# A change to a kernel

A Trainium2 kernel in raw Bass. Each change is traced through the code before it is run; then its result is given, and at the end why.

## The inputs

From the reference program:

~~~python
D_MODEL = 2048
BATCH = 1
SEQ = 256
DEPTH = 1
HEAD_DIM = 64
N_MIXERS = 4
HEADS_PER_MIXER = 8
GROUP_WIDTH = HEADS_PER_MIXER * HEAD_DIM
MIX_WIDTH = N_MIXERS * GROUP_WIDTH
N_HEADS_TOTAL = N_MIXERS * HEADS_PER_MIXER
SCALE = HEAD_DIM ** -0.5
REL_BUCKETS = 32
REL_MAX_DIST = 2048
DILATED_CONFIGS = ((128, 1), (512, 4), (2048, 16))
SWA_WINDOW = 128
SWA_KV_HEADS = 2
MOBA_BLOCK = 256
MOBA_TOPK = 3
NSA_KV_HEADS = 2
NSA_CMP_BLOCK = 32
NSA_CMP_STRIDE = 16
NSA_CMP_HIDDEN = 128
NSA_SLC_BLOCK = 64
NSA_SLC_TOPN = 16
NSA_WINDOW = 512
BAND_BLOCK = 128
QUERY_CHUNK = 64
N_EXPERTS = 16
N_EXPERT_GROUPS = 4
TOPK_GROUPS = 1
TOPK_EXPERTS = 2
D_EXPERT = 512
NORM_EPS = 1e-6
NEG_INF = -1e30
KV_B = SWA_KV_HEADS * HEAD_DIM
KV_D = NSA_KV_HEADS * HEAD_DIM
IN_COLS = sum(IN_SIZES)
D_HYENA = D_MODEL // 2
HYENA_GROUPS = 8
HYENA_ORDER = 2
HYENA_SHORT = 3
FILTER_EMB = 33
FILTER_ORDER = 64
FAST_DECAY = 0.3
SLOW_DECAY = 1.5
DECAY_TARGET = 1e-2
MOD_SHIFT = 0.0
N_DIR = 2
def setup_inputs(seed=0):
    out = dict(first_inputs(seed))
    for name, value in second_inputs(seed + 1).items():
        if name != "x":
            out[name + "_2"] = value
    return out
def setup_inputs(seed=0):
    import zlib
    import numpy as np
    out = dict(_drawn_inputs(seed))
    spreads = {}
    factors = {'norm1_g': 5.647, 'nsa_pe_k': 2.715, 'sinks': 8.0, 'mix_norm_g': 7.234, 'norm2_g': 4.425}
    for name, (base, spread) in spreads.items():
        noise = np.random.default_rng([zlib.crc32(name.encode()), seed]).standard_normal(out[name].shape)
        drawn = base * np.exp(spread * noise) if base else spread * noise
        out[name] = __import__('jax').numpy.asarray(drawn.astype(out[name].dtype))
    for name, factor in factors.items():
        out[name] = (out[name] * factor).astype(out[name].dtype)
    return out
~~~

## The kernel

This version passes the check below. Parts that the changes do not touch are left out, as marked.

~~~python
import math
from contextlib import ExitStack
import numpy as np
import concourse.bass as bass
from concourse import mybir
F32 = mybir.dt.float32
F32R = mybir.dt.float32r
ACT = mybir.ActivationFunctionType
ALU = mybir.AluOpType
AX = mybir.AxisListType.X
P = 128
T = 256
TH = T // P
D = 2048
DC = D // P
HD = 64
NH = 8
UNIT = 2048
HALF = UNIT // 2
ARENA = 14400
SLOTS = 4
SCALE = HD ** -0.5
EPS = 1e-6
NEG = -1e30
TINY = float(np.finfo(np.float32).tiny)
N_EXP = 16
N_CMP = 15
DF = 5632
CH = 1024
MAGIC = 1.5 * 2 ** 23
PI_IN = 3.1415925
TWO_PI = (6.28125, 0.0019350051879882812, 3.0199159819e-07)
# ... lines 33 to 38 stand in the diff
def late_at(kk):
    return (kk - LATE_FROM) % 5 if LATE_FROM <= kk < LATE_FROM + 5 * LATE_UNITS else None
LN_AT, SPATIAL_AT, GATED_AT = (0, 2, 3, 4), 13, 16
LAST_TURNS = {2: 10, 4: 11}
FORWARD_AT, INVERSE_AT = {1: 0, 5: 1, 12: 2, 16: 3}, {7: 0, 10: 1, 18: 2, 21: 3}
FILTERED_AT = {2: (0, 0), 3: (0, 1), 6: (1, 0), 7: (1, 1), 13: (2, 0), 14: (2, 1), 17: (3, 0), 18: (3, 1)}
GATE_AT = {8: (0, 0), 9: (0, 1), 11: (1, 0), 12: (1, 1), 19: (2, 0), 20: (2, 1), 22: (3, 0), 23: (3, 1)}
FLIP_AT, YHY_AT = 24, 27
FOURTH_HALVES, GAP_HALVES, GAP_ASIDES = 20, 8, 6
GAP_ASIDES_FROM = (23, 31, 47, 55)
def aside_table():
    counts = []
    for k in range(80):
        beside = 24 <= k < 32 or 48 <= k < 56 or 72 <= k < 80
        counts.append(0 if (k % 16 == 9 and not beside) or k in GAP_ASIDES_FROM else 1)
    counts[GAP_AT] += ASIDE_HALVES - FOURTH_HALVES - sum(counts)
    assert counts[GAP_AT] >= 0
    return counts
ASIDE = aside_table()
# ... lines 58 to 87 left out
    if p == N_EXP:
        return N_EXP - 1, 8 + u
    return (p, u) if u < 8 else (p - 1, u)
SPLIT = {"hyena": 0, "sgu_u": 24, "gate_hy": 32, "branch_hy": 48, "gate_sgu": 64}
BASE, UNITS = {}, 0
for _name, _n in PHASES:
    BASE[_name] = UNITS
    UNITS += _n
SIZE = dict(PHASES)
def across(n):
    if BASE["moe"] <= n < BASE["hyena"]:
        return moe_unit(n - BASE["moe"])[1] < 8
    return any(0 <= n - BASE[f"ffn_in{part}"] < SIZE[f"ffn_in{part}"] for part in range(3))
RING, RING_FROM, RING_TO = 6, BASE["moe"] + 56, BASE["moe"] + 176
RING_LESS = (RING_TO - RING_FROM) // SLOTS - (RING_TO - RING_FROM) // RING
def in_ring(n):
    return RING_FROM <= n < RING_TO
def slot_of(n):
    return (n - RING_FROM) % RING if in_ring(n) else n % SLOTS
# ... lines 107 to 114 stand in the diff
    m = n - RING_FROM
    return 2 * (n - RING + 2 - m % 2) if m >= RING else 2 * (n - SLOTS + 1) if m < SLOTS else 2 * (BASE["moe"] + 48)
COLS, NCOLS = {}, 0
for _name, _n in [("norm1", 16), ("norm2", 16), ("mixg", 16), ("normmix2", 16), ("normffn2", 16),
                  ("ada_b", 96), ("conv_w", 72), ("conv_b", 24), ("fb", 3), ("ffreq", 1), ("hyb", 16)]:
    COLS[_name] = NCOLS
    NCOLS += _n
TAB_ID, TAB_TRI, TAB_CADD, TAB_C01, NTAB = 0, 128, 144, 176, 208
def t5_buckets(dist):
    f = np.float32
    large = 16 + (np.log(np.maximum(dist, 1).astype(f) / f(16)) / f(math.log(2048 / 16)) * f(16)).astype(np.int32)
    return np.where(dist < 16, dist, np.minimum(large, 31))
def shape_tables():
    f = np.float32
    tab = np.zeros((P, NTAB), f)
    tab[:, TAB_ID:TAB_ID + P] = np.eye(P)
    tab[:, TAB_TRI:TAB_TRI + 16] = (np.arange(4)[None, :] < np.arange(4)[:, None]).reshape(1, 16)
    pos = np.arange(P)[:, None, None] + P * np.arange(TH)[None, :, None]
# ... lines 133 to 167 left out
    order = np.zeros((P, 384), f)
    order[:, 0:256] = np.arange(256)[None, :]
    order[:, 256:384] = np.arange(P)[:, None] < np.arange(P)[None, :]
    return dict(order=order, tab=tab, onehot=onehot, owner=owner, dft_k=dft_k, dft_z=dft_z, zt=zt, decay=decay)
class Chain:
    def __init__(self, engine, sem):
        self.engine, self.sem, self.n, self.off = engine, sem, 0, 0
    def __call__(self, instruction):
        self.n += 1
        instruction.then_inc(self.sem, 1)
        self.engine.wait_ge(self.sem, self.n + self.off)
    def enter(self, i, per):
        self.start, self.per, self.off = self.n, per, i * per
    def leave(self, times):
        assert self.n - self.start == self.per, (self.n - self.start, self.per)
        self.n, self.off = self.n + self.per * (times - 1), 0
def two_blocks(nc, d, out):
    with ExitStack() as ctx:
# ... lines 186 to 192 stand in the diff
            pass
        h_two = sb("h_two", [P, 2, DC, T], F32R)
        h_hi, h_lo = h_two[:, 0, :, :], h_two[:, 1, :, :]
        with nc.sbuf_tensor("under_r", [P, 2, 16 * T], F32) as under_r:
            pass
        r_two = sb("r_two", [P, 2, 16, T], F32R)
        r_hi, r_lo = r_two[:, 0, :, :], r_two[:, 1, :, :]
        n_hi = sb("n_hi", [P, DC, 24], F32R)
        n_lo = sb("n_lo", [P, DC, 24], F32R)
        cols = sb("cols", [P, NCOLS])
        tab = sb("tab", [P, NTAB])
        ones = sb("ones", [P, P])
        mod = sb("mod", [P, 6 * DC])
        gain = sb("gain", [P, DC])
        stat = sb("stat", [P, 160])
        gates = sb("gates", [P, TH, 24])
        comb = sb("comb", [P, TH, N_EXP])
        arena = sb("arena", [P, ARENA])
# ... lines 211 to 213 left out
            v = arena[0:parts, off:off + int(np.prod(shape))]
            if len(shape) == 2:
                v = v.rearrange("p (a b) -> p a b", a=shape[0])
            if len(shape) == 3:
                v = v.rearrange("p (a b c) -> p a b c", a=shape[0], b=shape[1])
            return v
        ident = tab[:, TAB_ID:TAB_ID + P]
        def col(name, n=1):
            return cols[:, COLS[name]:COLS[name] + n]
        qT2, toep2 = x[:, 0, :].rearrange("p (h t) -> p h t", h=8), x[:, 1, :].rearrange("p (h t) -> p h t", h=8)
        late_slot, late_c = at(4096, UNIT), at(6144, D)
        mod_sums, aside_sums = stat[:, 144:148], stat[:, 148:156]
        ps = ctx.enter_context(nc.psum_tensor("ps", [P, 8, 512], F32))
        brow = nc.dram_tensor("bias_rows", (32, 384), F32, kind="Internal").ap()
        kf_dram = nc.dram_tensor("filters", (4, P, 4 * 512), F32, kind="Internal").ap()
        sems = {}
        def sem(name):
            if name not in sems:
# ... lines 232 to 237 stand in the diff
        F_A, F_T, F_R, F_H = 1792, 2048, 2304, 2560
        F_SUM, F_DIFF = 12032, 12288
        F_KO0, F_TAPS, F_ABS, F_KO1 = 2816, 5376, 7424, 9472
        rn_all, bias_cols, bias_diag = stat[:, 12:28], stat[:, 136:140], at(13856, 4, P)
        F_RELB, F_ONEH, F_BOUT, F_HYB = F_KO1, F_KO1 + 32, F_KO1 + 416, F_KO1 + 1024
        c_row = under_r[:, 0, D:2 * D]
        c_fourth = x[:, 1, :]
        def aside_place(j):
            half, last = slice(j % 2 * HALF, (j % 2 + 1) * HALF), under_r[:, 1, D + HALF:2 * D]
            if j < ASIDE_HALVES - FOURTH_HALVES:
                return (under_r[:, 1, D:D + HALF], last, at(11936, HALF))[j % 3], c_row[:, half]
            return (under_h[:, 0, 0:HALF], last, under_h[:, 0, HALF:D])[j % 3], c_fourth[:, half]
        w4 = under_h[:, 0, 0:D].rearrange("p (b n) -> p b n", b=4)
        decay = under_h[:, 1, 0:2048].rearrange("p (b t n) -> p b t n", b=2, t=2)
        taps = [at(F_TAPS, 4, 512), under_r[:, 0, 0:D].rearrange("p (a n) -> p a n", a=4)]
        taps_abs = [at(F_ABS, 4, 512), under_r[:, 1, 0:D].rearrange("p (a n) -> p a n", a=4)]
        ko = [at(F_KO0, 4, 512), at(F_KO1, 4, 512)]
        qT, kT, v_a = at(0, 8, T), at(2048, 4, T), at(4096, TH, 512)
# ... lines 256 to 275 left out
        gp = BASE["mix_part"] // SLOTS
# ... lines 277 to 294 left out
        count_up, before = at(12864, T), at(13120, P)
# ... lines 296 to 311 left out
        kfs = [under_r[:, 0, b * UNIT:(b + 1) * UNIT].rearrange("p (a n) -> p a n", a=2) for b in range(2)]
# ... lines 313 to 320 left out
        def ring_unit(slot):
            return raw[:, slot, :] if slot < SLOTS else at(4096 + (slot - SLOTS) * UNIT, UNIT)
        def ring_pair(slot):
            return raw[:, slot:slot + 2, :].rearrange("p s n -> p (s n)") if slot < SLOTS else at(4096, 2 * UNIT)
        def halves(n, k, s, whole):
# ... lines 326 to 331 left out
            if not across(n):
                return raw[:, s, (k % 2) * HALF:(k % 2 + 1) * HALF], whole
            quarter = raw[:, s, :].rearrange("p (j c n) -> p c j n", j=4, c=4)
            return quarter[:, 2 * (k % 2):2 * (k % 2) + 2], whole.rearrange("p (c j n) -> p c j n", c=2, j=4)
        block = ctx.enter_context(nc.Block())
        def group_base(phase):
            return BASE[phase] // SLOTS
        def run_groups(engine, phase, body, per_iter=1, before=None, after=None, unrolled=False):
            gb, n = group_base(phase), SIZE[phase] // SLOTS // per_iter
# ... lines 341 to 344 left out
                    body(gb + per_iter * i, i, final and i == n - 1)
                return
            if body_n == 1:
                body(gb, 0, False)
            elif body_n > 1:
                with engine.Fori(0, body_n) as i:
                    if before:
                        before(i)
                    body(gb + per_iter * i, i, False)
                if after:
                    after(body_n)
            if final:
                if before:
                    before(0)
                body(gb + per_iter * (n - 1), n - 1, True)
                if after:
                    after(1)
        @block.sync
        def _(sp):
# ... lines 364 to 379 stand in the diff
                    for s in range(SLOTS):
                        sp.wait_ge(lo_ready, 8 * g + 2 * s - 6)
                        sp.dma_start(raw[:, s, :],
                                     sp_units[bass.ds(ADA_UNITS + 4 * g + s, 1)].rearrange("a p n -> (a p) n"))\
                            .then_inc(landed[s], 16)
            def weight(n):
                unit = n - BASE["mix_part"]
                if unit >= 0:
                    block_of, mixer = divmod(unit, 3) if unit < 12 else (unit - 12, 3)
                    unit = 4 * block_of + (0, 2, 1, 3)[mixer]
                sp.wait_ge(lo_ready, 2 * n - 6)
                sp.dma_start(raw[:, n % SLOTS, :], sp_units[ADA_UNITS + BASE["mix_part"] + unit]).then_inc(landed[n % SLOTS], 16)
            def aside(j):
                if j >= ASIDE_HALVES:
                    return
                if j >= 3:
                    sp.wait_ge(sem("aside_done"), j - 2)
                if j == ASIDE_HALVES - FOURTH_HALVES:
                    sp.wait_ge(half_done, 8 * gp)
                sp.dma_start(aside_place(j)[0], sp_units[FIRST_UNITS + j // 2][:, j % 2 * HALF:(j % 2 + 1) * HALF])\
# ... lines 400 to 403 left out
            sp.wait_ge(sem("kf_stored1"), 32)
# ... lines 405 to 431 left out
            sp.wait_ge(sem("routed"), 1)
            group = []
            for n in range(SIZE["moe"]):
                p, u = moe_unit(n)
                if p // 4 == len(group):
                    group.append(sp.value_load(route[0:1, p // 4:p // 4 + 1], min_val=0, max_val=3))
                unit = BASE["moe"] + n
                first = 48 * group[p // 4] + (ADA_UNITS + BASE["moe"] + 12 * (p % 4))
                if in_ring(unit) and u < 8:
                    if u % 2:
                        continue
                    sp.wait_ge(lo_ready, split_ahead(unit + 1))
                    eight = sp_units[bass.ds(first, 8)].rearrange("(j w) p n -> w p j n", w=2)[u // 4][:, :, u % 4 * 512:u % 4 * 512 + 1024]
                    place = ring_pair(slot_of(unit)).rearrange("p (j n) -> p j n", j=4)
                    for half in range(2):
                        sp.dma_start(place[:, 2 * half:2 * half + 2], eight[:, 2 * half:2 * half + 2])\
                            .then_inc(landed[slot_of(unit) + half], 16)
                    continue
                sp.wait_ge(lo_ready, split_ahead(unit))
                if in_ring(unit):
                    sp.dma_start(ring_unit(slot_of(unit)), sp_units[bass.ds(first + u, 1)].rearrange("a p n -> (a p) n"))\
                        .then_inc(landed[slot_of(unit)], 16)
                elif u < 8:
                    quarter = sp_units[bass.ds(first, 8)].rearrange("(j w) p n -> w p j n", w=2)[u // 4][:, :, u % 4 * 512:u % 4 * 512 + 512]
                    sp.dma_start(raw[:, n % SLOTS, :].rearrange("p (j n) -> p j n", j=4), quarter).then_inc(landed[n % SLOTS], 16)
                else:
                    sp.dma_start(raw[:, n % SLOTS, :], sp_units[bass.ds(first + u, 1)].rearrange("a p n -> (a p) n"))\
                        .then_inc(landed[n % SLOTS], 16)
            stream(group_base("hyena"), group_base("ffn_in0"))
            for part in range(3):
                for n in range(SIZE[f"ffn_in{part}"]):
                    unit = BASE[f"ffn_in{part}"] + n
                    first = ADA_UNITS + unit - n % 8
                    quarter = sp_units[first:first + 8].rearrange("(j w) p n -> w p j n", w=2)[n // 4 % 2][:, :, n % 4 * 512:n % 4 * 512 + 512]
                    sp.wait_ge(lo_ready, 2 * unit - 6)
                    sp.dma_start(raw[:, n % SLOTS, :].rearrange("p (j n) -> p j n", j=4), quarter).then_inc(landed[n % SLOTS], 16)
                stream(group_base(f"ffn_down{part}"), group_base(f"ffn_down{part}") + SIZE[f"ffn_down{part}"] // SLOTS)
            for n, (h, half) in enumerate(((1, 0), (0, 0), (1, 1), (0, 1))):
                cut = slice(half * HALF, (half + 1) * HALF)
                if n == 1:
                    sp.wait_ge(sem("norm_xa"), norm_count("y", "xa", 1))
                else:
                    sp.wait_ge(sem("y_ready"), max(n, 1))
                sp.dma_start(out[0, h * P:(h + 1) * P, cut], x[:, h, cut]).then_inc(sem("y_stored"), 16)
            sp.wait_ge(sem("y_stored"), 32 * TH)
        @block.gpsimd
        def _(pool):
            def load(name, *pairs):
                for dst, src in pairs:
                    pool.dma_start(dst, src).then_inc(sem(name), 16)
            load("ld_small", (cols[:, :], d["cols"]), (tab[:, :], d["tab"]))
            pool.memset(ones[:, :], 1.0).then_inc(sem("ones_set"), 1)
            load("ld_bias", (at(F_RELB, 32, parts=32), d["rel_bias"]), (arena[32:36, F_RELB:F_RELB + 32], d["owner"]),
# ... lines 485 to 487 left out
            load("ld_block", (w4[0:64], d["filt_w4"][:, :, 0:512].rearrange("b p n -> p b n")),
                 (w4[64:128], d["filt_w4"][:, :, 512:1024].rearrange("b p n -> p b n")),
                 (decay.rearrange("p b t n -> p b (t n)"), d["decay"][0:2].rearrange("b p n -> p b n")))
            load("ld_x", (x[:, :, :], x_rows))
            pool.wait_ge(sem("bias_rows_out"), 1)
            pool.dma_start(brow, at(F_BOUT, 384, parts=32)).then_inc(sem("brow_stored"), 16)
            pool.wait_ge(sem("brow_stored"), 16)
            for b in range(4):
                pool.wait_ge(sem("spectrum_out"), 4 * b + 4)
                pool.dma_start(kf_dram[b], ko[b % 2].rearrange("p a n -> p (a n)")).then_inc(sem(f"kf_stored{b % 2}"), 16)
            pool.wait_ge(sem("kf_stored0"), 32)
            pool.wait_ge(sem("kf_stored1"), 32)
            pool.wait_ge(sem("norm_lo"), norm_count("h1", "lo", 4))
            load("ld_narrow", (at(12960, DC, 24), d["w_gate_nsa"]))
            def toeplitz(m, toep):
                src = bass.AP(tensor=brow.tensor, offset=8 * m * 384 + 1, ap=[[1, P], [384, 8], [1, T]])
                load("ld_toep" if m in (0, 3) else "ld_toep2", (toep, src))
            def empty_halves(q):
                pool.memset(q[64:128, 0:8:2, :], 0.0).then_inc(sem("ones_set"), 1)
                pool.memset(q[0:64, 1:8:2, :], 0.0).then_inc(sem("ones_set"), 1)
            empty_halves(qT)
# ... lines 509 to 515 stand in the diff
            toeplitz(1, toep2)
            load("ld_cmp", (w1k, d["w1k"]))
            pool.wait_ge(sem("cmp_hidden"), 2)
            empty_halves(qT2)
            toeplitz(3, toep)
            pool.wait_ge(sem("aside_done"), ASIDE_HALVES)
            load("ld_router", (at(ro, DC, 16), d["router_w"]), (at(ro + 256, 16), d["router_bias"].partition_broadcast(P)))
            load("ld_x", (x[:, 1, :], x_rows[:, 1, :]))
            pool.wait_ge(sem("att_out"), 82)
            load("ld_x", (x[:, 0, :], x_rows[:, 0, :]))
            pool.wait_ge(sem("norm_lo"), norm_count("mixD", "lo", 1))
# ... lines 527 to 533 stand in the diff
                load(f"ld_kf{b % 2}", (kfs[b % 2].rearrange("p a n -> p (a n)"), kf_dram[b]))
            def backward(src, width):
                last = src[:, width - 1:width]
                return bass.AP(tensor=last.tensor, offset=last.offset, ap=[list(last.ap[0]), [-1, width]])
            for n in range(24):
                pool.wait_ge(sem("conv_out"), n + 1)
                if n >= 16:
                    pool.wait_ge(sem("seq_t"), (n - 16) // 2 + 1)
                low, high = cvT[:, n, 0:P], backward(cvT[:, n, P:T], P)
                if n < 16:
                    pool.tensor_tensor(fold[:, n % 16, 0:P], low, high, ALU.add)
                    pool.tensor_tensor(fold[:, n % 16, P:T], low, high, ALU.subtract).then_inc(sem("folded"), 1)
                else:
                    pool.tensor_copy(fold[:, n % 16, P:T], high).then_inc(sem("folded"), 1)
                if n == 1:
                    load("ld_dftz", (dft_fwd.rearrange("p a n -> p (a n)"), d["dft_z"][:, 0:512]),
                         (dft_inv.rearrange("p a n -> p (a n)"), d["dft_z"][:, 512:1024]))
                    load_filter(0)
                    load_filter(1)
# ... lines 553 to 572 left out
            gate_sums(1)
            filter_sums(2)
            filter_sums(3)
            gate_sums(2)
            gate_sums(3)
            pool.wait_ge(sem("gate_add"), 8)
            load("ld_sgu", (at(4096, CH), d["ln_g"].partition_broadcast(P)), (at(5120, CH), d["ln_b"].partition_broadcast(P)),
                 (wsT, d["w_s"]), (at(9216, 1024, parts=1), d["b_s"]))
            pool.wait_ge(sem("cols_added"), 2 + 8)
            load("ld_row", (row, d["norm_final_g"].partition_broadcast(P)))
        @block.scalar
        def _(act):
            fewer = {"landed": 0}
            def hi(g, k):
                s, static = (k // 2) % SLOTS, isinstance(g, int)
                n = 4 * g + k // 2 if static else -1
                if k % 2 == 0 and static:
                    act.wait_ge(landed[slot_of(n)], 16 * landing_of(n))
# ... lines 591 to 597 stand in the diff
                act.activation(dst, src, ACT.Copy).then_inc(hi_ready, 1)
            def load_mod(dst, j):
                act.wait_ge(ada_done, j)
                act.dma_start(dst, d["mod_units"][bass.ds(j - ADA_UNITS, 1)].rearrange("a p n -> (a p) n"))\
                    .then_inc(sem("mod_landed"), 16)
            def phase(name, step=None, per_iter=1, unrolled=False):
                fewer["landed"] = RING_LESS if BASE[name] >= RING_TO else 0
                def body(g, i, final):
                    for k in range(8 * per_iter):
                        if not (final and k + 3 >= 8 * per_iter):
                            hi(g, k + 3)
                        if step:
                            step(g, i, k)
                run_groups(act, name, body, per_iter, unrolled=unrolled)
            def done(g, k):
                act.wait_ge(half_done, 8 * g + (k + 1))
            def copy(dst, src):
                return act.activation(dst, src, ACT.Copy)
            act.dma_start(c_row, d["c_row"].partition_broadcast(P)).then_inc(sem("ld_c_front"), 16)
            act.dma_start(at(F_DFT, 1024), d["dft_k"]).then_inc(sem("ld_dft"), 16)
            act.wait_ge(sem("ld_c_front"), 16)
            act.activation(c_row, c_row, ACT.Silu).then_inc(sem("c_ready"), 1)
# ... lines 620 to 784 left out
            copy(c_fourth, c_row).then_inc(sem("c_moved"), 1)
# ... lines 786 to 863 left out
            sorted_pair(3)
            hi(gm, 2)
            sorted_hi(3)
            tile_of = []
            def hidden_hi(q):
                act.wait_ge(sem("hidden_t"), q + 1)
                if q < 4:
                    for t in range(TH):
                        ins = copy(r_hi[:, 0:4, t * P:(t + 1) * P], ps[:, 4 + t, :].rearrange("p (f n) -> p f n", f=4))
                else:
                    ins = copy(r_hi[:, 0:4, 0:P], ps[:, 2 * (q % 2), :].rearrange("p (f n) -> p f n", f=4))
                ins.then_inc(sem("hidden_hi"), 1)
            def expert_step(p, k, kk):
                if kk == 0:
                    act.wait_ge(sem("norm_lo"), norm_count("hs", "lo", 4))
                if kk == 4:
                    act.wait_ge(sem("routed"), 1)
                    tile_of.extend(act.value_load(route[0:1, 4 + s:5 + s], min_val=0, max_val=1) for s in range(3))
# ... lines 882 to 888 stand in the diff
                if k == 7:
                    done(gm, kk)
                    if p:
                        act.wait_ge(sem("hidden_pair"), p)
                    if p < 4:
                        act.activation(g_tok[:, :, :], ps[:, 0:2, :], ACT.Silu).then_inc(sem("hidden_silu"), 1)
                    else:
                        act.activation(g_tok[:, 0, :], ps[:, 2 * (p % 2), :], ACT.Silu).then_inc(sem("hidden_silu"), 1)
                if p in ROW_EXPERTS and k == 6:
                    q = ROW_EXPERTS.index(p)
                    act.wait_ge(sem("row_mm"), DC + 4 * q + 4)
                    copy(row[:, q * 512:(q + 1) * 512], ps[:, 3, :]).then_inc(sem("row_ready"), 1)
                if k == 18 and p % 4 == 3 and p < 15:
                    s = p // 4
                    act.wait_ge(half_done, 8 * gm + moe_at(p) + 16)
                    copy(hs_hi, h_hi[:, :, bass.ds(P * tile_of[s], P)]).then_inc(sem("hs_hi"), 1)
            def end_squares(cb):
                cut = slice(512 * cb, 512 * cb + 512)
# ... lines 907 to 1004 left out
            def merged_hi(g, i, k):
                act.wait_ge(sem("merged_f"), 8 * i + k + 5)
                copy(h_hi[:, bass.ds(8 * i + k, 1), :], mf[:, k % 2:k % 2 + 1, :]).then_inc(sem("merged_hi"), 1)
# ... lines 1008 to 1060 left out
        def _(dve):
            ch = Chain(dve, sem("dve_chain"))
            def lo(g, k):
                s = (k // 2) % SLOTS
# ... lines 1065 to 1112 left out
                    if c % 2 == 0:
                        dve.wait_ge(sem("norm_t"), norm_count(name, "t", c // 2 + 1))
                    src_ps = ps[:, TURN_BANKS.get(name, range(4))[c // 2 % 4], (c % 2) * T:(c % 2 + 1) * T]
                    if bias is None:
                        ins = dve.tensor_scalar(f[:, c, :], src_ps, gain[:, c:c + 1], None, ALU.mult)
                    else:
                        ins = dve.tensor_scalar(f[:, c, :], src_ps, gain[:, c:c + 1], bias[:, c:c + 1], ALU.mult, ALU.add)
                    if c % 4 == 3:
                        ins.then_inc(sem("norm_f"), 1)
                        dve.wait_ge(sem("norm_f"), norm_count(name, "f", c // 4 + 1))
                        if split and c >= 7:
                            low(c - 7)
                        if early and c == early_at:
                            early()
                if split:
                    low(tiles - 4)
            def modulation(first, count):
                for n in range(first, first + count):
# ... lines 1131 to 1138 stand in the diff
                        dve.tensor_tensor(mod[:, n - 3:n + 1], mod_sums, col("ada_b", 96)[:, n - 3:n + 1], ALU.add)\
                            .then_inc(mod_ready, 1)
            def aside(k):
                for j in range(sum(ASIDE[:k]), sum(ASIDE[:k + 1])):
                    aside_half(j)
            def aside_half(j):
                u, (slot, c) = FIRST_UNITS + j // 2, aside_place(j)
                if j == ASIDE_HALVES - FOURTH_HALVES:
                    dve.wait_ge(sem("c_moved"), 1)
                dve.wait_ge(sem(f"aside_landed{j % 3}"), 16 * (j // 3) + 16)
                dve.tensor_tensor_reduce(slot, slot, c, 1.0, 0.0, ALU.mult, ALU.add, aside_sums[:, j % 8:j % 8 + 1])\
                    .then_inc(sem("aside_done"), 1)
                if j % 8 == 7:
                    dve.wait_ge(sem("aside_done"), j + 1)
                    ch(dve.tensor_tensor(mod_sums, aside_sums[:, 0:8:2], aside_sums[:, 1:8:2], ALU.add))
                    dve.tensor_tensor(mod[:, u - 3:u + 1], mod_sums, col("ada_b", 96)[:, u - 3:u + 1], ALU.add)\
                        .then_inc(mod_ready, 1)
                    dve.wait_ge(mod_ready, u // 4 + 1)
            def late_modulation(i):
# ... lines 1158 to 1160 left out
                dve.tensor_tensor_reduce(late_slot, late_slot, late_c, 1.0, 0.0, ALU.mult, ALU.add, mod_sums[:, 0:1])\
                    .then_inc(ada_done, 1)
                dve.wait_ge(ada_done, n + 1)
                dve.tensor_tensor(mod[:, bass.ds(n, 1)], mod_sums[:, 0:1], cols[:, bass.ds(n + COLS["ada_b"], 1)], ALU.add)\
# ... lines 1165 to 1230 left out
            dve.sem_inc(ada_done, ADA_UNITS - FIRST_UNITS)
            dve.wait_ge(mod_ready, FIRST_UNITS // 4)
# ... lines 1233 to 1242 left out
            def scores(first, n, sink, out_of, bias, beside=None, partial=False):
                for t in range(n + 2):
                    a = first + t
                    if t < n:
# ... lines 1247 to 1251 left out
                        for col, (lo_k, width) in enumerate(((0, P), (P, T))):
                            s = ps[:, b, lo_k:lo_k + width]
                            last = bias[:, t % 8, width - 1:width]
                            back = bass.AP(tensor=last.tensor, offset=last.offset, ap=[list(last.ap[0]), [-1, width]])
# ... lines 1256 to 1300 left out
            mixer_unit("mixA", 16)
            phase("c_k")
            mixer_split(0, "mixA", 0)
            phase("c_v")
            dve.wait_ge(sem("ld_toep2"), 16)
            scores(8, 8, False, head_out, toep2, "b_q")
            mixer_unit("mixC", 32)
            phase("small", per_iter=2)
            dve.wait_ge(sem("ld_cmp"), 64)
            dve.wait_ge(sem("small_out"), 5)
            for n in range(2):
                for par in range(2):
                    for part in range(2):
                        src = smk[0:64, 1 + n, :, 16 * part:16 * part + 240].rearrange("p g (n b) -> p b g n", b=16)
                        dst = blocks[64 * par:64 * par + 64, n, 240 * part:240 * part + 240]\
                            .rearrange("p (r g n) -> p r g n", r=8, g=2)
                        pe_v = peT[:, n, 16 * part:16 * part + 16].rearrange("p (r q) -> p q r", q=2)[:, par, :]
                        dve.tensor_tensor(dst, src[:, par:16:2, :, :],
# ... lines 1319 to 1325 stand in the diff
            scores(16, 8, True, head_out, toep2, "d_q")
            lo(gp, 3)
            mixer_unit("mixB", 48)
            lo(gp, 4)
            dve.wait_ge(sem("cmp_s"), 1)
            v15 = lambda v: v[:, :, :, 0:N_CMP]
            add, keep = (tab[:, o:o + 32].rearrange("p (a b) -> p a b", a=2)[:, :, 0:N_CMP].unsqueeze(1)
                         .broadcast_to([P, 8, 2, N_CMP]) for o in (TAB_CADD, TAB_C01))
            ch(dve.tensor_scalar(v15(cs), v15(ps[:, 2, 0:256].rearrange("p (a b c) -> p a b c", a=8, b=2)), SCALE, None, ALU.mult))
            ch(dve.tensor_tensor(v15(cs), v15(cs), add, ALU.add))
            cm, cden = stat[:, 48:64], stat[:, 64:80]
            ch(dve.tensor_reduce(cm.rearrange("p (a b) -> p a b", a=8), v15(cs), AX, ALU.max, negate=True))
            bc = cm.rearrange("p (a b) -> p a b", a=8).unsqueeze(3).broadcast_to([P, 8, 2, N_CMP])
            dve.tensor_tensor(v15(cs), v15(cs), bc, ALU.add).then_inc(sem("cmp_max"), 1)
            lo(gp, 5)
            dve.wait_ge(sem("cmp_exp"), 1)
            dve.tensor_tensor(v15(cp), v15(cp), keep, ALU.mult).then_inc(sem("cmp_p"), 1)
            mixer_split(1, "mixB", 2)
# ... lines 1344 to 1415 left out
            def add_cols(first, per_cb):
                def step(g, i, k):
# ... lines 1418 to 1423 left out
                    for h in range(TH):
                        o = x[:, h, bass.ds(512 * per * i + 512 * cb, 512)] if not isinstance(i, int) else \
# ... lines 1426 to 1525 left out
            def place_weights():
# ... lines 1527 to 1529 left out
                ch(dve.tensor_copy(comb_slot[:, 0, :].rearrange("p (a e) -> p a e", a=TH), comb_sorted[:, :, bass.ds(4 * group[0], 4)]))
                flat = at(12752, TH * N_EXP)
                for s in range(1, 4):
                    ch(dve.tensor_copy(comb_slot[:, s, 0:4], flat[:, bass.ds(16 * tile_of[s - 1] + 4 * group[s], 4)]))
# ... lines 1534 to 1540 left out
            def down_out(q, cb, kk):
# ... lines 1542 to 1550 left out
                else:
                    s = q // 4
                    dve.wait_ge(sem("down_out"), 16 + 4 * (s - 1))
                    o = at(0, TH * D)[:, bass.ds(D * tile_of[s - 1] + 512 * cb, 512)]
# ... lines 1555 to 1563 left out
            def expert_step(p, k, kk):
# ... lines 1565 to 1577 left out
                if k == 15:
                    done(gm, kk)
                    dve.wait_ge(sem("hidden_silu"), p + 1)
                    if p:
                        dve.wait_ge(sem("hidden_t"), p)
                    for t in range(TH if p < 4 else 1):
                        bank = 2 + t if p < 4 else 2 * (p % 2) + 1
                        ins = dve.scalar_tensor_tensor(hid_tok[:, t, :], g_tok[:, t, :],
                                                       comb_slot[:, p // 4, 4 * t + p % 4:4 * t + p % 4 + 1], ps[:, bank, :],
                                                       ALU.mult, ALU.mult)
                    ins.then_inc(sem("hidden_pair"), 1)
                if p + 1 in ROW_EXPERTS and k == 10:
                    gate_diag(ROW_EXPERTS.index(p + 1))
                if k >= 16 and k % 2:
                    down_out(p - 1, (k - 16) // 2, kk)
                if k == 18 and p % 4 == 3 and p < 15:
                    dve.wait_ge(half_done, 8 * gm + moe_at(p) + 16)
                    dve.tensor_copy(hs_lo, h_lo[:, :, bass.ds(P * tile_of[p // 4], P)]).then_inc(sem("hs_lo"), 1)
# ... lines 1596 to 1602 stand in the diff
                    dve.wait_ge(sem("x_moe"), 2 * cb + h + 1)
                    dve.tensor_tensor(xr[:, h, cut], x[:, h, cut], row_x1[:, cut], ALU.mult).then_inc(sem("x1_rows"), 1)
            for p in range(N_EXP + 1):
                if p == N_EXP:
                    hidden_lo(N_EXP - 1)
                for k in range(moe_at(p + 1) - moe_at(p) if p < N_EXP else 8):
                    kk = moe_at(p) + k
                    lo(gm, kk + 3)
                    if p < N_EXP:
                        expert_step(p, k, kk)
                    elif k % 2:
                        down_out(N_EXP - 1, k // 2, kk)
                        if k >= 3:
                            add_unsorted(k // 2 - 1)
            add_unsorted(3)
            def norm_scales(name):
                dve.wait_ge(sem("norm_rt"), norm_count(name, "rt", 1))
                dve.reciprocal(stat[:, 6:8], stat[:, 4:6]).then_inc(sem("norm_rs"), 1)
# ... lines 1621 to 1647 left out
            def conv_step(g, i, k):
# ... lines 1649 to 1652 left out
                tile = cvT[:, bass.ds(4 * i + s, 1), :].rearrange("p a n -> p (a n)")
                w = [cols[:, bass.ds(4 * i + (s + COLS["conv_w"] + 24 * j), 1)] for j in range(3)]
                b = cols[:, bass.ds(4 * i + (s + COLS["conv_b"]), 1)]
# ... lines 1656 to 1692 left out
            def conv_parts(s):
# ... lines 1694 to 1697 left out
                if s == FLIP_AT:
                    last = ident[:, P - 1:P]
                    turned = bass.AP(tensor=last.tensor, offset=last.offset, ap=[list(last.ap[0]), [-1, P]])
# ... lines 1701 to 1773 left out
            def merge_step(g, i, k):
# ... lines 1775 to 1778 left out
                ch(dve.tensor_tensor(m, sg2[:, bass.ds(8 * i + k, 1), :], ps[:, k % 4:k % 4 + 1, 0:T], ALU.mult))
                dve.tensor_tensor(m, m, sg1[:, bass.ds(8 * i + k, 1), :], ALU.add).then_inc(sem("merged_f"), 1)
# ... lines 1781 to 1796 left out
                out2_adds(g, i, k)
            phase("out2", out2_step, per_iter=2, unrolled=True)
            turned_lo(3)
            dve.wait_ge(sem("cols_added"), 2 + 8)
            ch(dve.tensor_tensor_reduce(xhat[:, 1, 0:512], x[:, 1, 1536:2048], x[:, 1, 1536:2048], 1.0, 0.0, ALU.mult, ALU.add,
                                        block_sums[:, 0, 1, 3:4]))
            dve.wait_ge(sem("norm_sq"), norm_count("hf", "sq", 7))
            ch(dve.tensor_reduce(stat[:, 0:2], block_sums[:, 0], AX, ALU.add))
            dve.tensor_scalar(stat[:, 2:4], stat[:, 0:2], 1.0 / D, EPS, ALU.mult, ALU.add).then_inc(sem("norm_ms"), 1)
            dve.wait_ge(sem("norm_rt"), norm_count("hf", "rt", 1))
            dve.reciprocal(stat[:, 6:8], stat[:, 4:6]).then_inc(sem("norm_rs"), 1)
            dve.wait_ge(sem("norm_rs"), norm_count("hf", "rs", 1))
            def ffn_lo(q, b):
                dve.wait_ge(sem("hidden_hi"), N_EXP + q + 1)
                for h in range(TH):
                    o = slice(h * P, (h + 1) * P)
                    ins = dve.tensor_tensor(h_lo[:, 4 * b:4 * b + 4, o], ps[:, 6 + h, :].rearrange("p (f n) -> p f n", f=4),
                                            h_hi[:, 4 * b:4 * b + 4, o].bitcast(F32), ALU.subtract)
                ins.then_inc(sem("hidden_lo"), 1)
# ... lines 1816 to 1822 stand in the diff
            for part in range(3):
                q0, per_cb = sum(FFN_BLOCKS[:part]), FFN_BLOCKS[part]
                adds = add_cols(8 + 4 * part, per_cb)
                def ffn_step(g, i, k, q0=q0):
                    if k == 3 and i:
                        ffn_lo(q0 + i - 1, i - 1)
                    if k == 15:
                        done(g, k)
                        dve.wait_ge(sem("hidden_silu"), N_EXP + q0 + i + 1)
                        if q0 + i:
                            dve.wait_ge(sem("hidden_t"), N_EXP + q0 + i)
                        for h in range(TH):
                            ins = dve.scalar_tensor_tensor(hid_tok[:, h, :], ps[:, 2 + h, :], stat[:, 6 + h:7 + h], g_tok[:, h, :],
                                                           ALU.mult, ALU.mult)
                        ins.then_inc(sem("hidden_pair"), 1)
                def last_step(g, i, k, q0=q0, per_cb=per_cb, adds=adds):
                    if i == 0 and k == 3:
                        ffn_lo(q0 + per_cb - 1, per_cb - 1)
                    adds(g, i, k)
# ... lines 1842 to 2453 left out
def _layout(a):
    c = np.ascontiguousarray
    lay = lambda v: v.reshape(-1, P).T
    def fm(w):
        return [w[:, j:j + P].reshape(DC, P, P).transpose(1, 0, 2).reshape(P, UNIT) for j in range(0, w.shape[1], P)]
    def rows(w):
        return [w[:, j:j + P].T for j in range(0, w.shape[1], P)]
    def tm(w):
        return [w[r:r + 512, j:j + 512].reshape(4, P, 512).transpose(1, 0, 2).reshape(P, UNIT)
                for j in range(0, w.shape[1], 512) for r in range(0, w.shape[0], 512)]
    def br(w):
        return [w[:, j:j + 2 * P].reshape(8, P, 2, P).transpose(1, 2, 0, 3).reshape(P, UNIT) for j in range(0, w.shape[1], 2 * P)]
# ... lines 2466 to 2486 left out
    stream = np.stack(units)
# ... lines 2488 to 2498 left out
    d = dict(shape_tables(), stream=stream, mod_units=late, cols=cols, x=a["x"][0], c_row=a["c"].reshape(-1), rel_bias=a["rel_bias"])
    d["w_gate_nsa"] = sec[16].reshape(DC, P, 24).transpose(1, 0, 2)
    d["router_w"] = a["router_w"].reshape(DC, P, N_EXP).transpose(1, 0, 2)
    d["router_bias"], d["sinks"], d["final_g"], d["norm_final_g"] = a["router_bias"], a["sinks"][0], a["final_g"], a["norm_final_g_2"]
# ... lines 2503 to 2524 left out
~~~

## The check

Each version is built for the chip and then run in the instruction-level simulator with its race detector on. The run must end, and the outputs must be finite and agree with the reference within bounds. A version can fail by a data race, a semaphore race, a deadlock, NaN or inf, wrong values, a read of memory that it has not written, or a refusal by the build. The simulator fills memory that was never written with NaN and refuses most reads of bytes that still belong to an earlier tile.

## Change 1, to the kernel above

~~~diff
--- before.py
+++ after.py
@@ -33,6 +33,8 @@
 ADA_UNITS = 5 * DC
 LATE_UNITS = DC
 FIRST_UNITS = 32
+FIRST_SLOTS = 8
+FIRST_LANDINGS = FIRST_UNITS // FIRST_SLOTS
 ASIDE_HALVES = 2 * (ADA_UNITS - FIRST_UNITS)
 GAP_AT = 71
 LATE_FROM = 12
@@ -107,8 +109,8 @@
 def landing_of(n):
     m = n - RING_FROM
     if in_ring(n):
-        return m // RING + 1 + ((FIRST_UNITS + RING_FROM) // SLOTS if m % RING < SLOTS else 0)
-    return (FIRST_UNITS + n) // SLOTS + 1 - (RING_LESS if n >= RING_TO else 0)
+        return m // RING + 1 + FIRST_LANDINGS + (RING_FROM // SLOTS if m % RING < SLOTS else 0)
+    return FIRST_LANDINGS + n // SLOTS + 1 - (RING_LESS if n >= RING_TO else 0)
 def split_ahead(n):
     if not in_ring(n):
         return 2 * n - 6
@@ -186,7 +188,11 @@
         def sb(name, shape, dt=F32):
             return ctx.enter_context(nc.sbuf_tensor(name, shape, dt))
         raw = sb("raw", [P, SLOTS, UNIT])
+        with nc.sbuf_tensor("under_w_hi", [P, 2, UNIT], F32) as under_w_hi:
+            pass
         w_hi = sb("w_hi", [P, 4, HALF], F32R)
+        with nc.sbuf_tensor("under_w_lo", [P, 2, UNIT], F32) as under_w_lo:
+            pass
         w_lo = sb("w_lo", [P, 4, HALF], F32R)
         x = sb("x", [P, TH, D])
         with nc.sbuf_tensor("under_h", [P, 2, DC * T], F32) as under_h:
@@ -232,6 +238,12 @@
                 sems[name] = ctx.enter_context(nc.semaphore(name))
             return sems[name]
         landed = [sem(f"landed{s}") for s in range(RING)]
+        def first_slot(n):
+            s = n % FIRST_SLOTS
+            return raw[:, s, :] if s < SLOTS else (under_w_hi, under_w_lo)[(s - SLOTS) // 2][:, s % 2, :]
+        def first_landed(n):
+            s = n % FIRST_SLOTS
+            return landed[s] if s < RING else sem("first_landed6" if s == 6 else "first_landed7")
         ada_done, hi_ready, lo_ready, half_done = sem("ada_done"), sem("hi_ready"), sem("lo_ready"), sem("half_done")
         mod_ready = sem("mod_ready")
         F_DFT, F_ZT, F_W1, F_W2, F_W3 = 0, 1280, 1536, 1600, 1664
@@ -364,16 +376,13 @@
             for dst, src in ((at(F_ZT, T, parts=33), d["zt"]), (at(F_W1, 64, parts=33), d["filt_w1"]),
                              (at(F_W2, 64, parts=64), d["filt_w2"]), (at(F_W3, 64, parts=64), d["filt_w3"])):
                 sp.dma_start(dst, src).then_inc(sem("ld_filt"), 16)
+            sp_units = d["stream"]
+            for n in range(FIRST_UNITS):
+                if n >= FIRST_SLOTS:
+                    sp.wait_ge(ada_done, n - FIRST_SLOTS + 1)
+                sp.dma_start(first_slot(n), sp_units[n]).then_inc(first_landed(n), 16)
             for s in range(SLOTS):
-                sp.dma_start(raw[:, s, :], d["stream"][s]).then_inc(landed[s], 16)
-            sp_units = d["stream"]
-            with sp.Fori(1, FIRST_UNITS // SLOTS) as g:
-                for s in range(SLOTS):
-                    sp.wait_ge(ada_done, 4 * g + s - 3)
-                    sp.dma_start(raw[:, s, :], sp_units[bass.ds(4 * g + s, 1)].rearrange("a p n -> (a p) n"))\
-                        .then_inc(landed[s], 16)
-            for s in range(SLOTS):
-                sp.wait_ge(ada_done, FIRST_UNITS - 3 + s)
+                sp.wait_ge(ada_done, FIRST_UNITS - FIRST_SLOTS + s + 1)
                 sp.dma_start(raw[:, s, :], sp_units[ADA_UNITS + s]).then_inc(landed[s], 16)
             def stream(first, last):
                 with sp.Fori(first, last) as g:
@@ -509,7 +518,7 @@
             empty_halves(qT2)
             toeplitz(0, toep)
             toeplitz(2, toep2)
-            load("ld_sink", (stat[:, 32:40], d["sinks"].partition_broadcast(P)))
+            load("ld_row", (stat[:, 32:40], d["sinks"].partition_broadcast(P)))
             pool.wait_ge(sem("att_out"), 16)
             load("ld_cmp", (w1v, d["w1v"]), (w2c, d["w2kv"]), (peT, d["pe"]))
             pool.wait_ge(sem("att_out"), 16 * 2)
@@ -527,7 +536,7 @@
             load("ld_router", (at(12864, 384), d["order"]))
             pool.wait_ge(sem("norm_lo"), norm_count("hs", "lo", 4))
             pool.wait_ge(half_done, 8 * group_base("moe") + 6)
-            load("ld_c", (late_c, d["c_row"].partition_broadcast(P)))
+            load("ld_row", (late_c, d["c_row"].partition_broadcast(P)))
             pool.wait_ge(sem("hidden_t"), N_EXP)
             load("ld_row", (row_x1, d["final_g"].partition_broadcast(P)))
             def load_filter(b):
@@ -591,7 +600,7 @@
                     if in_ring(n) and across(n) and slot_of(n) % 2 == 0:
                         act.wait_ge(landed[slot_of(n) + 1], 16 * landing_of(n + 1))
                 elif k % 2 == 0:
-                    act.wait_ge(landed[s], 16 * (FIRST_UNITS // SLOTS + 1 - fewer["landed"]) + 16 * (g + k // 8))
+                    act.wait_ge(landed[s], 16 * (FIRST_LANDINGS + 1 - fewer["landed"]) + 16 * (g + k // 8))
                 if not (static and 8 * g + k < 4):
                     act.wait_ge(half_done, 8 * g + (k - 3))
                 src, dst = halves(n, k, s, w_hi[:, k % 4, :])
@@ -882,7 +891,7 @@
                 if late_at(kk) == 0:
                     load_mod(late_slot, (kk - LATE_FROM) // 5 + ADA_UNITS)
                 if kk == LATE_FROM + 2:
-                    act.wait_ge(sem("ld_c"), 16)
+                    act.wait_ge(sem("ld_row"), 32)
                     act.activation(late_c, late_c, ACT.Silu).then_inc(sem("c_ready"), 1)
                 if k == 2 and p:
                     hidden_hi(p - 1)
@@ -1131,8 +1140,8 @@
                     s = n % SLOTS
                     if s == 0 and n:
                         dve.wait_ge(mod_ready, n // 4)
-                    dve.wait_ge(landed[s], 16 * (n // SLOTS) + 16)
-                    dve.tensor_tensor_reduce(raw[:, s, :], raw[:, s, :], c_row, 1.0, 0.0, ALU.mult, ALU.add, mod_sums[:, s:s + 1])\
+                    dve.wait_ge(first_landed(n), 16 * (n // FIRST_SLOTS) + 16)
+                    dve.tensor_tensor_reduce(first_slot(n), first_slot(n), c_row, 1.0, 0.0, ALU.mult, ALU.add, mod_sums[:, s:s + 1])\
                         .then_inc(ada_done, 1)
                     if s == 3:
                         dve.wait_ge(ada_done, n + 1)
@@ -1319,7 +1328,7 @@
                                           pe_v.unsqueeze(2).unsqueeze(3).broadcast_to([64, 8, 2, N_CMP]), ALU.add)\
                             .then_inc(sem("blocks_ready"), 1)
             mixer_split(2, "mixC", 1)
-            dve.wait_ge(sem("ld_sink"), 16)
+            dve.wait_ge(sem("ld_row"), 16)
             ch(dve.tensor_scalar(stat[:, 40:48], stat[:, 32:40], -1.0, None, ALU.mult))
             aside(GAP_AT)
             dve.wait_ge(sem("ld_toep2"), 32)
@@ -1596,7 +1605,7 @@
             def add_unsorted(cb):
                 cut = slice(512 * cb, 512 * cb + 512)
                 if cb == 0:
-                    dve.wait_ge(sem("ld_row"), 16)
+                    dve.wait_ge(sem("ld_row"), 48)
                 for h in range(TH):
                     dve.wait_ge(sem("unsorted"), 2 * cb + h + 1)
                     dve.tensor_tensor(x[:, h, cut], x[:, h, cut], ps[:, 2 * cb + h, :], ALU.add).then_inc(sem("x_moe"), 1)
@@ -1816,7 +1825,7 @@
             def last_rows(cb):
                 cut = slice(512 * cb, 512 * cb + 512)
                 if cb == 0:
-                    dve.wait_ge(sem("ld_row"), 32)
+                    dve.wait_ge(sem("ld_row"), 64)
                 dve.wait_ge(sem("cols_added"), 2 + 16 + cb + 1)
                 for h in range(TH):
                     dve.tensor_tensor(xf[:, h, cut], x[:, h, cut], row[:, cut], ALU.mult).then_inc(sem("last_rows"), 1)
~~~

### Trace

1. The hunks, in order.
- Constants: FIRST_SLOTS = 8, FIRST_LANDINGS = 32 // 8 = 4.
- `landing_of`: the offset contributed by the first 32 units changes, for `landed[0..5]`.
- SBUF: `under_w_hi` and `under_w_lo`, each [P, 2, 2048] F32, opened and closed before `w_hi` and `w_lo`.
- `first_slot`, `first_landed`: eight places, and semaphores `landed[0..5]`, `first_landed6`, `first_landed7`.
- SP: the first 32 loads are unrolled over eight places, and the four loads of ADA_UNITS + s wait for different `ada_done` values.
- Pool: `ld_sink` and `ld_c` become `ld_row`.
- ACT: the dynamic `landed` wait uses FIRST_LANDINGS, and `ld_c` 16 becomes `ld_row` 32.
- DVE: `modulation` reads and writes `first_slot(n)`. The `ld_sink` 16 wait becomes `ld_row` 16, and the `ld_row` waits go from 16 to 48 and from 32 to 64.

2. Space and aliasing. `under_w_hi` holds 2 * 2048 * 4 = 16384 bytes per partition, and `w_hi` holds 4 * 1024 * 4 = 16384. The first is freed immediately before the second is taken, so the second covers the same bytes and the total does not grow. `under_h` and `under_r` stand in the same relation to `h_two` and `r_two`. `under_w_hi` lies over quarters 0 to 3 of `w_hi`: place 4 covers quarters 0 and 1, and place 5 covers quarters 2 and 3. Places 6 and 7 cover `w_lo` alike.

3. First loads, by hand. Units 0 to 7 go to places 0 to 7 without a wait. Unit 8 waits `ada_done` ≥ 1, which is set by the reduction of unit 0 in place 0. Unit 20 goes to place 4 and waits 13, which is unit 12, the previous user of that place. Unit 31 goes to place 7 and waits 24, which is unit 23. Does a semaphore ever carry two DMAs in flight? Each reload follows the reduction that had waited for the full earlier landing, so only one is in flight. DVE waits 16 * (n // 8) + 16: 16 for unit 7, 48 for unit 20, 64 for unit 31. Each is exactly the sum delivered by then. `first_slot(6)` gives index (6 - 4) // 2 = 1, so `under_w_lo[:, 0, :]`; `first_slot(5)` gives `under_w_hi[:, 1, :]`. The shapes are [P, 2048] throughout.

4. The next four loads. `ADA_UNITS + s` enters `raw[:, s, :]` after `ada_done` ≥ 25 + s. Units 24 to 27 are the last users of places 0 to 3, and unit 24 + s raises the count to 25 + s. This closes exactly.

5. Counts of `landed`. Slots 0 to 3 receive 4 first landings, then unit 0 of the stream is the fifth: `landing_of(0)` = 4 + 0 + 1 = 5. The dynamic wait is 16 * (4 + 1) + 16 * (g + k // 8), equal to 80 at g = 0. In the ring, m = 4 uses `landed[4]`: 0 + 1 + 4 = 5, matching four first landings plus one. For m = 0 the count is 1 + 4 + RING_FROM // 4, which matches the four first landings and the stream before the ring. After the ring, RING_LESS is subtracted as formerly. `landed[5]` likewise takes units 5, 13, 21 and 29. All counts agree.

6. The modulation body. `mod_sums[:, s:s+1]` still uses s = n % 4, and `dve.wait_ge(mod_ready, n // 4)` holds its reuse until the group's sum was taken. The reduction has two SBUF inputs starting at partition 0, so the quadrant rule in the Trainium skill is met. Nothing new is read before `sp.dma_start` fills it, since each read follows its landing.

7. Semaphore number. Two names appear and two, `ld_sink` and `ld_c`, disappear from the printed lines, so the net change is zero.

8. `ld_row`. Increments in Pool order: sinks 16, `late_c` 32, `row_x1` 48, final row 64. Can the second be issued while the first is in flight, so that partial increments mix? DVE waits 16 before the B scores. Pool issues `late_c` only after `norm_lo` of "hs" and `half_done` 8 * group_base("moe") + 6, which lie past that DVE wait. ACT waits 32 at kk = LATE_FROM + 2 = 14, and `row_x1` follows `hidden_t` ≥ 16, which needs ACT's later `hidden_silu` steps. DVE waits 48 in `add_unsorted(0)`, and the final row follows `cols_added` ≥ 10, past it. One load is in flight at a time and the thresholds 16, 32, 48, 64 match.

9. Reuse of `w_hi` by ACT. Question: can `hi(0, 0)` write quarter 0 while unit 28 still waits to be reduced in place 4? Its own waits give `landed[0]` ≥ 80, hence only `ada_done` ≥ 25, and `8 * g + k < 4` skips `half_done`. Unit 28 needs 29 and unit 29 needs 30. The former code's landing implied 29 through the load itself, but there `w_hi` held nothing else. So `hi` alone does not order this; the order must come from ACT's position.

10. That position. ACT's first `hi` calls stand in the omitted lines 620 to 784. The printed DVE lines have `dve.wait_ge(mod_ready, FIRST_UNITS // 4)` ahead of the part holding h1's `norm_split`, the last part of its normalisation. That wait implies all 32 reductions. If ACT makes its first `hi` after a result of that `norm_split`, the writes are ordered; if it makes them before, they race. The printed `sorted_pair(3)`, `hi(gm, 2)`, `sorted_hi(3)` shows priming set among normalisation steps elsewhere, which favours the ordered case without proving it.

11. Reuse of `w_lo`. Its writer `lo` is on DVE, which also makes the reductions of units 30 and 31. Their landings are complete before those reductions, so no DMA write can follow. Whether a same-engine wait separates them is closed by the `mod_ready` 8 wait, which follows `ada_done` ≥ 32.

12. Weighing. Counts, places, semaphore merging and space all close. The riskiest new access is ACT's first write of `w_hi` over units 28 and 29; the line expected to close it is DVE's wait on `mod_ready`, through the normalisation that ACT consumes. No printed line shows a fault, so a pass is forecast, with a data race there as the chief alternative.

Verdict before the run: it passes the check (chance of passing: 64 in 100).

### Result

The version passed the check. It also gave the right result on a Trainium2 chip.

## Why change 1 passed

A near version deadlocked:

~~~text
DeadlockException: Deadlock detected!
simulate(): machine quiescent with 52 timeline(s) still parked — deadlock:
  core 0 I-10827: parked on SemWait { wait: SyncWait { sync_type: semaphore, id: 108, ant_name: Some("lo_ready"), wait_mode: sem_ge_imm, wait_value: Some(1), wait_reg: None }, receive_overhead_ns: 29 }
  core 0 I-10844
~~~

From that version to this one:

~~~diff
--- before.py
+++ after.py
@@ -111,5 +111,5 @@
     if in_ring(n):
         return m // RING + 1 + FIRST_LANDINGS + (RING_FROM // SLOTS if m % RING < SLOTS else 0)
-    return (FIRST_UNITS + n) // SLOTS + 1 - (RING_LESS if n >= RING_TO else 0)
+    return FIRST_LANDINGS + n // SLOTS + 1 - (RING_LESS if n >= RING_TO else 0)
 def split_ahead(n):
     if not in_ring(n):
@@ -601,5 +601,5 @@
                         act.wait_ge(landed[slot_of(n) + 1], 16 * landing_of(n + 1))
                 elif k % 2 == 0:
-                    act.wait_ge(landed[s], 16 * (FIRST_UNITS // SLOTS + 1 - fewer["landed"]) + 16 * (g + k // 8))
+                    act.wait_ge(landed[s], 16 * (FIRST_LANDINGS + 1 - fewer["landed"]) + 16 * (g + k // 8))
                 if not (static and 8 * g + k < 4):
                     act.wait_ge(half_done, 8 * g + (k - 3))
~~~

The place most easily broken is the landing count. Before the change, `landed[0]` to `landed[3]` each took 32 / 4 = 8 landings from the first units. With eight places they take 32 / 8 = 4, so unit 0 of the stream is the fifth landing on `landed[0]`, worth 5 * 16 = 80. The line that keeps this right is `return FIRST_LANDINGS + n // SLOTS + 1 - ...`, with its twin `16 * (FIRST_LANDINGS + 1 - fewer["landed"])`; both give 80 for unit 0.

The near version kept `(FIRST_UNITS + n) // SLOTS + 1` and `FIRST_UNITS // SLOTS + 1`. Both give 9, so ACT waits for 144 while only 80 can arrive. The next load of that slot, unit 4, waits for `lo_ready` at 2 * 4 - 6 = 2. No hi half is made, so likely no lo half follows. The message fits: it names a wait on `lo_ready` for 1, so not even one lo half was counted. The part of the message shown does not name the wait on `landed`; that link is inferred from the two lines that differ. In the kernel before the change the value 144 was right, because eight landings came first.

The rule comes from the code: a wait's value must be one that its loads can reach, and it must count the load that the wait guards.

The trace in hindsight. The forecast was right. Step 5 decided it: "`landing_of(0)` = 4 + 0 + 1 = 5", and 80 for the dynamic wait, both of which recount.



Step 10 rests on left-out lines: the place of h1's normalisation and ACT's first `hi` calls are not printed, and `sorted_pair(3)` is only an analogy. Step 11 also relies on the unprinted position of the first `lo` call after the `mod_ready` wait. In step 8, the link from `hidden_t` back to ACT is not printed.

The pass settles for the simulator's race detector the doubt of steps 9 and 10 about `w_hi` over units 28 and 29; the chip run gave the right result, which alone does not prove the order.

To carry over. When a change spreads the same loads over more slots, recount for each slot's semaphore how many landings it gets, and check every later wait on it, both in the helper and in any loop that writes the count out again.
